# A change to a kernel

A Trainium2 kernel in Tile. Each change is traced through the code before it is run; then its result is given, and at the end why.

## The inputs

From the reference program:

~~~python
D_MODEL = 1024
BATCH = 1
SEQ = 2048
DEPTH = 1
D_MIX = 2 * D_MODEL
D_MLSTM = D_MIX // 2
NH_MLSTM = 8
DH_MLSTM = D_MLSTM // NH_MLSTM
MLSTM_CHUNK = 128
D_LRU = D_MIX - D_MLSTM
NB_LRU = 8
BS_LRU = D_LRU // NB_LRU
LRU_C = 8.0
CONV_W = 4
N_EXPERTS = 32
N_GROUPS = 8
EXPERTS_PER_GROUP = N_EXPERTS // N_GROUPS
TOP_K = 2
D_FF = D_MODEL // 2
MOE_BLOCK = 128
DEEPNORM_ALPHA = (2 * DEPTH) ** 0.25
DEEPNORM_BETA = (8 * DEPTH) ** -0.25
LN_EPS = 1e-5
N_IN = 4 * D_MLSTM + 2 * NH_MLSTM + 2 * D_LRU
IN_SPLITS = (2 * D_MLSTM, 3 * D_MLSTM, 4 * D_MLSTM, 4 * D_MLSTM + NH_MLSTM,
             4 * D_MLSTM + 2 * NH_MLSTM, 4 * D_MLSTM + 2 * NH_MLSTM + D_LRU)
kernel_name = "hymba_mlstm_rglru_deepnorm_grouped_moe"
~~~

The reference program's inputs, by name, type and shape:

~~~text
x: float32 [1, 2048, 1024]
c: float32 [1, 1024]
w_ada: float32 [1, 1024, 6144]
b_ada: float32 [1, 6144]
w_in: float32 [1, 1024, 6160]
b_in: float32 [1, 6160]
w_conv_m: float32 [1, 4, 2048]
b_conv_m: float32 [1, 2048]
mh_norm_g: float32 [1, 1024]
w_conv_r: float32 [1, 4, 1024]
b_conv_r: float32 [1, 1024]
w_a: float32 [1, 8, 128, 128]
b_a: float32 [1, 1024]
w_x: float32 [1, 8, 128, 128]
b_x: float32 [1, 1024]
lru_lambda: float32 [1, 1024]
lru_norm_g: float32 [1, 1024]
w_out: float32 [1, 2048, 1024]
w_router: float32 [1024, 32]
b_router: float32 [32]
w_gate: float32 [1, 32, 1024, 512]
w_up: float32 [1, 32, 1024, 512]
w_down: float32 [1, 32, 512, 1024]
ln_g: float32 [1, 2, 1024]
ln_b: float32 [1, 2, 1024]
~~~

## The kernel

This version passes the check below. Parts that the changes do not touch are left out, as marked.

~~~python
import math
import concourse.bass as bass
import concourse.tile as tile
from concourse import mybir
from concourse.masks import make_identity
F32 = mybir.dt.float32
F32R = mybir.dt.float32r
I32 = mybir.dt.int32
AF = mybir.ActivationFunctionType
ALU = mybir.AluOpType
PSUM = bass.MemoryType.PSUM
DRAM = bass.MemoryType.DRAM
P = 128
D = 1024
S = 2048
KD = D // P
NT = S // P
CH = 512
NCHUNK = S // CH
JC = CH // P
NH = 8
EPS = 1e-5
ALPHA = 2.0 ** 0.25
NE = 32
DFF = 512
BIG = 1e30
LROW = S // P * NE
GC0 = math.sqrt(2.0 / math.pi)
GC1 = GC0 * 0.044715
SQRT_DH = math.sqrt(128.0)
def bc(ap, shape):
    return ap.to_broadcast(shape)
class Slots:
    def __init__(self):
        self.n = 0
        self.pieces = {}
    def at(self, d, f):
        self.pieces.setdefault(self.n + d, []).append(f)
    def end(self):
        n = self.n
        self.n += 1
        for f in self.pieces.pop(n, []):
            f()
    def drain(self):
        while self.pieces:
            self.end()
def mixer_phase(tc, A, cn, y_dram, rows_dram, dec_dram, mods_dram):
    nc = tc.nc
    ident = cn["ident"]
    mask = cn["mask"]
    tri = cn["tri"]
    ones = cn["ones"]
    expm = cn["mhalf"]
    tiny = cn["tiny"]
    w_in = A["w_in"][0]
    import contextlib
    es = contextlib.ExitStack()
    with es:
        kp = es.enter_context(tc.tile_pool(name="kp", bufs=1, reuse_waits="tile"))
        sp = es.enter_context(tc.tile_pool(name="sp", bufs=4, reuse_waits="tile"))
        xp = es.enter_context(tc.tile_pool(name="xp", bufs=4, reuse_waits="tile"))
        ps = es.enter_context(tc.tile_pool(name="ps", bufs=1, space=PSUM, reuse_waits="tile"))
        start = tc.tile_pool(name="start", bufs=1, reuse_waits="tile")
        stp = start.__enter__()
        def mm(*a, **k):
            tc.keep_in_program_order(nc.tensor.matmul(*a, **k))
        def tpose(o, i, idn=ident):
            tc.keep_in_program_order(nc.tensor.transpose(o, i, idn))
        def X(shape=(P, D)):
            return xp.tile(list(shape), F32, tag="x", name="x")
        def T(tag, bufs=1, shape=(P, CH), dt=F32):
            return tp.tile(list(shape), dt, tag=tag, name=tag, bufs=bufs)
        def pacc():
            return ps.tile([P, CH], F32, tag="acc", name="acc", bufs=3)
        def ptr():
            return ps.tile([P, CH], F32, tag="tr", name="tr", bufs=2)
        stA = stp.tile([P, P], F32, name="stA")
# ... lines 78 to 83 left out
        def load_x(c):
            zt[c] = []
            for j in range(JC):
                x = X()
                r0 = c * CH + j * P
                nc.sync.dma_start(x, A["x"][0, r0:r0 + P, :])
                zt[c].append(x)
        def norm_x(c):
            for x in zt[c]:
                st = sp.tile([P, 2, 6], F32, tag="st", name="st")
                for i in range(2):
                    nc.vector.bn_stats(st[:, i, :], x[:, i * 512:(i + 1) * 512])
                mv = sp.tile([P, 2], F32, tag="mv", name="mv")
                nc.vector.bn_aggr(mv, st.rearrange("p a b -> p (a b)"))
                rs = sp.tile([P, 1], F32, tag="rs", name="rs")
                nc.vector.tensor_scalar(rs, mv[:, 1:2], EPS, None, ALU.add)
                nc.gpsimd.tensor_tensor(rs, rs, expm[:, 0:1], ALU.pow)
                nc.vector.tensor_scalar(x, x, mv[:, 0:1], rs, ALU.subtract, ALU.mult)
        load_x(0)
        wa_t = []
        for k in range(KD):
            wa = stp.tile([P, 2 * D], F32, tag="wa", name="wa", bufs=4)
            nc.sync.dma_start(wa, A["w_ada"][0, k * P:(k + 1) * P, 0:2 * D])
            wa_t.append(wa)
        stB = stp.tile([P, P], F32, name="stB")
# ... lines 109 to 114 left out
        colA = kp.tile([P, P], F32, name="colA")
        colB = kp.tile([P, P], F32, name="colB")
# ... lines 117 to 121 left out
        cc = kp.tile([P, KD], F32, name="cc")
        ch_ = sp.tile([P, KD], F32, tag="s8", name="ch_")
# ... lines 124 to 126 left out
        acc1 = stp.tile([P, 2 * D], F32, name="acc1")
        pm = kp.tile([P, 16], F32, name="pm")
# ... lines 129 to 142 left out
        sh1 = kp.tile([P, KD], F32, name="sh1")
        sc1 = kp.tile([P, KD], F32, name="sc1")
        nc.vector.tensor_add(sh1, pm[:, 0:8], colA[:, 104:112])
        nc.vector.scalar_tensor_tensor(sc1, pm[:, 8:16], 1.0, colA[:, 112:120], ALU.add, ALU.add)
        cwm = kp.tile([P, 64], F32, name="cwm")
        nc.vector.tensor_scalar(cwm, colA[:, 0:64], 0.5, None, ALU.mult)
        cbm = kp.tile([P, 16], F32, name="cbm")
        nc.vector.tensor_scalar(cbm, colB[:, 48:64], 0.5, None, ALU.mult)
        hbo = kp.tile([P, 8], F32, name="hbo")
# ... lines 152 to 154 left out
        hbg = kp.tile([P, 16], F32, name="hbg")
        nc.vector.tensor_scalar(hbg, colB[:, 72:88], 0.5, None, ALU.mult)
        def log1p_exp_neg_abs(x, z, p, w):
            nc.scalar.activation(z, x, AF.Abs)
            nc.scalar.activation(z, z, AF.Exp, scale=-1.0)
            nc.vector.tensor_scalar(p, z, 2.0, None, ALU.add)
            nc.vector.reciprocal(p, p)
            nc.vector.tensor_mul(z, z, p)
            nc.vector.tensor_mul(w, z, z)
            nc.vector.tensor_scalar(p, w, 1.0 / 17.0, None, ALU.mult)
            for q in (15, 13, 11, 9, 7, 5, 3):
                nc.vector.scalar_tensor_tensor(p, p, 1.0 / q, w, ALU.add, ALU.mult)
            nc.vector.scalar_tensor_tensor(z, p, 1.0, z, ALU.add, ALU.mult)
            nc.vector.tensor_scalar(z, z, 2.0, None, ALU.mult)
        lam = colA[:, 120:128]
        spz = kp.tile([P, 8], F32, name="spz")
        lp1 = sp.tile([P, 8], F32, tag="s8", name="lp1")
        lp2 = sp.tile([P, 8], F32, tag="s8", name="lp2")
# ... lines 173 to 175 left out
        sp2 = kp.tile([P, 8], F32, name="sp2")
        sp4 = kp.tile([P, 8], F32, name="sp4")
        nc.vector.tensor_scalar(sp2, spz, 2.0, None, ALU.mult)
        nc.vector.tensor_scalar(sp4, spz, -4.0, None, ALU.mult)
        cst = kp.tile([P, NH, 130], F32, name="cst")
        c4 = [None]
        hst = kp.tile([P, 8], F32, name="hst")
        halo = kp.tile([P, 24, 3], F32, name="halo")
# ... lines 184 to 186 left out
        for i in range(2):
            v_ = kp.tile([P, JC, 130], F32, name=f"vaug{i}")
            nc.gpsimd.memset(v_[:, :, 128:130], 1.0)
            vaug.append(v_)
        decb = kp.tile([P, 2, NH, JC], F32, name="decb")
        colsC = [kp.tile([P, JC, 24], F32, name=f"colsC{i}") for i in range(2)]
        gcar = kp.tile([NH, 1], F32, name="gcar")
        nc.gpsimd.memset(gcar, 0.0)
        bif = kp.tile([40, 1], F32, name="bif")
        nc.gpsimd.memset(bif, 0.0)
        stk = kp.tile([40, CH], F32, name="stk")
        nc.gpsimd.memset(stk, 0.0)
        wif = stp.tile([P, KD * 40], F32, name="wif").rearrange("p (k n) -> p k n", n=40)
        nc.gpsimd.memset(wif, 0.0)
        nc.sync.dma_start(wif[:, :, 0:8], w_in[:, 4096:4104].rearrange("(k p) n -> p k n", p=P))
        nc.sync.dma_start(wif[:, :, 32:40], w_in[:, 4104:4112].rearrange("(k p) n -> p k n", p=P))
        nc.sync.dma_start(bif[0:8], A["b_in"][0, 4096:4104].rearrange("(h o) -> h o", o=1))
        nc.sync.dma_start(bif[32:40], A["b_in"][0, 4104:4112].rearrange("(h o) -> h o", o=1))
        ifh = kp.tile([P, KD, 40], F32R, name="ifh")
        ifl = kp.tile([P, KD, 40], F32R, name="ifl")
        nc.scalar.activation(ifh, wif, AF.Copy)
        nc.vector.tensor_sub(ifl, wif, ifh.bitcast(F32))
        start.__exit__(None, None, None)
        tp = es.enter_context(tc.tile_pool(name="tp", bufs=1, reuse_waits="tile"))
        rp = es.enter_context(tc.tile_pool(name="rp", bufs=2, reuse_waits="tile"))
        wp = es.enter_context(tc.tile_pool(name="wp", bufs=5, reuse_waits="tile"))
        up = es.enter_context(tc.tile_pool(name="up", bufs=2, reuse_waits="tile"))
        uT = {}
        def emit_uT(c):
            uh = up.tile([P, KD, CH], F32R, tag="uh", name="uh")
            ul = up.tile([P, KD, CH], F32R, tag="ul", name="ul")
            uT[c] = (uh, ul)
            return [lambda ks=ks: emit_uT_k(c, ks) for ks in ((0, 1), (2, 3), (4, 5), (6, 7))]
        def emit_uT_k(c, ks):
            uh, ul = uT[c]
            for k in ks:
                t = ptr()
                for j in range(JC):
                    tpose(t[:, j * P:(j + 1) * P], zt[c][j][:, k * P:(k + 1) * P])
                u = T("th" if k % 2 else "y", 1 if k % 2 else 2)
                nc.scalar.activation(uh[:, k, :], t, AF.Identity, scale=sc1[:, k:k + 1], bias=sh1[:, k:k + 1])
                if c == 0 and k % 2 == 0:
                    nc.vector.tensor_scalar(u, t, sc1[:, k:k + 1], sh1[:, k:k + 1], ALU.mult, ALU.add)
                else:
                    nc.scalar.activation(u, t, AF.Identity, scale=sc1[:, k:k + 1], bias=sh1[:, k:k + 1])
                nc.vector.tensor_sub(ul[:, k, :], u, uh[:, k, :].bitcast(F32))
        LRU, HEAD = (4112, 5136), (0, 1024, 2048, 3072)
        order = [(LRU, 0), (LRU, 1), (HEAD, 0)] + [u for n in range(1, NH - 1) for u in ((HEAD, n), (LRU, n + 1))]
        order.append((HEAD, NH - 1))
        seq = [base + n * P for half in range(2) for bases, n in order for base in bases]
        wq = {}
        wstate = {"next": 0, "free": 5}
        def load_w(most=99):
            while wstate["free"] > 0 and wstate["next"] < min(len(seq), most):
                i = wstate["next"]
                col = seq[i]
                raw = rp.tile([P, KD, P], F32, tag="raw", name="raw")
                nc.sync.dma_start(raw, w_in[:, col:col + P].rearrange("(k p) n -> p k n", p=P))
                wh = wp.tile([P, KD, P], F32R, tag="wh", name="wh")
                wl = wp.tile([P, KD, P], F32R, tag="wl", name="wl")
                nc.scalar.activation(wh, raw, AF.Copy)
                nc.vector.tensor_sub(wl, raw, wh.bitcast(F32))
                wq[i] = (wh, wl)
                wstate["next"] += 1
                wstate["free"] -= 1
        def proj(wh, wl, c, m=P):
            uh, ul = uT[c]
            p = pacc()
            n = 0
            for k in range(KD):
                for a, b in ((wh, ul), (wh, uh), (wl, uh)):
                    mm(p[:m], a[:, k, :], b[:, k, :], start=(n == 0), stop=(n == 3 * KD - 1))
                    n += 1
            return p
        slots = Slots()
        at, end_slot = slots.at, slots.end
        def gates(c):
            p = proj(ifh, ifl, c, 40)
            ift = T("kw", 1)[0:40]
            nc.scalar.activation(ift, p[0:40], AF.Identity, bias=bif)
            cc_ = colsC[c % 2]
            r = {}
            def g1():
                t = ptr()[:, :JC * 40].rearrange("p (j n) -> p j n", n=40)
                for j in range(JC):
                    tpose(t[:, j, :], ift[:, j * P:(j + 1) * P], ident[:40, :40])
                r["i"] = t[:, :, 0:8]
                f = sp.tile([P, JC, NH], F32, tag="gf", name="gf", bufs=1)
                nc.vector.tensor_copy(f, t[:, :, 32:40])
                z, q, w = (sp.tile([P, JC, NH], F32, tag=x_, name=x_, bufs=1) for x_ in ("gz", "gq", "gw"))
                log1p_exp_neg_abs(f, z, q, w)
                nc.vector.scalar_tensor_tensor(f, f, 0.0, z, ALU.min, ALU.subtract)
                r["lf"] = f
            def g2():
                pb = ptr()[:, 480:480 + JC * NH].rearrange("p (j n) -> p j n", n=NH)
                mm(pb, tri, r["lf"], start=True, stop=True)
                ab = sp.tile([P, JC, 40], F32, tag="ab", name="ab", bufs=1)
                nc.vector.tensor_copy(ab[:, :, 8:40], bc(pb[:, :, None, :], [P, JC, 4, NH]))
                nc.vector.tensor_sub(ab[:, :, 0:8], r["i"], ab[:, :, 32:40])
                nc.vector.tensor_copy(cc_[:, :, 0:8], ab[:, :, 0:8])
                r["ab"] = ab
            def g3():
                t = ptr()
                for j in range(JC):
                    tpose(t[0:40, j * P:(j + 1) * P], r["ab"][:, j, :])
# ... lines 292 to 294 left out
                mp = sp.tile([NH, JC], F32, tag="mp", name="mp")
                nc.vector.tensor_copy(mp[:, 0:1], gcar)
                for j in range(JC):
                    js = slice(j * P, (j + 1) * P)
                    e_ = (j + 1) * P
                    nc.vector.tensor_tensor_scan(g[:, js], ones[0:NH], a[:, js], mp[:, j:j + 1], ALU.mult, ALU.max)
                    nxt = mp[:, j + 1:j + 2] if j < JC - 1 else gcar
                    nc.vector.tensor_add(nxt, g[:, e_ - 1:e_], b[:, e_ - 1:e_])
                g3_ = g.rearrange("h (j t) -> h j t", t=P)
                nc.sync.dma_start(rows_dram[0, :, c * CH:(c + 1) * CH], g)
                wi = T("y", 2)[0:NH]
                nc.vector.tensor_sub(wi.rearrange("h (j t) -> h j t", t=P), bc(mp[:, :, None], [NH, JC, P]), g3_)
                nc.scalar.activation(wi, wi, AF.Exp)
                nc.sync.dma_start(rows_dram[1, :, c * CH:(c + 1) * CH], wi)
                dc = sp.tile([NH, JC], F32, tag="dc", name="dc")
                nc.vector.tensor_sub(dc, mp, g[:, P - 1:CH:P])
                nc.scalar.activation(dc, dc, AF.Exp)
                nc.sync.dma_start(dec_dram[c], dc)
                nc.sync.dma_start(decb[:, c % 2], dec_dram[c:c + 1].to_broadcast([P, NH, JC]))
                nc.vector.tensor_sub(a.rearrange("h (j t) -> h j t", t=P),
                                     a.rearrange("h (j t) -> h j t", t=P), bc(g3_[:, :, P - 1:P], [NH, JC, P]))
                nc.scalar.activation(stk[0:8], a, AF.Exp)
                nc.vector.tensor_add(b, b, g)
                nc.scalar.activation(stk[32:40], b, AF.Exp, scale=-1.0)
            def g4():
                t = ptr()[:, :JC * 40].rearrange("p (j n) -> p j n", n=40)
                for j in range(JC):
                    tpose(t[:, j, :], stk[:, j * P:(j + 1) * P], ident[:40, :40])
                nc.vector.tensor_copy(cc_[:, :, 8:16], t[:, :, 0:8])
                nc.vector.tensor_scalar(cc_[:, :, 16:24], t[:, :, 32:40], SQRT_DH, None, ALU.mult)
            at(1, g1)
            at(4, g2)
            at(5, g3)
            at(7, g4)
            end_slot()
        def conv(x, w0, w1, w2, w3, bias, tag):
            y = T(tag, 2)
            nc.gpsimd.tensor_scalar(y, x[:, 0:CH], w0, bias, ALU.mult, ALU.add)
            for s_, w in ((1, w1), (2, w2), (3, w3)):
                op = nc.vector.scalar_tensor_tensor(y, x[:, s_:s_ + CH], w, y, ALU.mult, ALU.add)
            tc.keep_in_program_order(op)
            return y
        def evac_halo(p, hi, bias, tag):
            x = T(tag, 1, (P, CH + 4))
            nc.vector.tensor_copy(x[:, 0:3], halo[:, hi, :])
            nc.scalar.activation(x[:, 3:3 + CH], p, AF.Identity, bias=bias)
            nc.vector.tensor_copy(halo[:, hi, :], x[:, CH:CH + 3])
            return x
        def head(h, c, W):
            cc_ = colsC[c % 2]
            cs_ = slice(c * CH, (c + 1) * CH)
            va = vaug[c % 2]
            gB = T("gB", 2)
            nc.sync.dma_start(gB, rows_dram[0, h:h + 1, cs_].to_broadcast([P, CH]))
            wB = T("wB", 2)
            nc.sync.dma_start(wB, rows_dram[1, h:h + 1, cs_].to_broadcast([P, CH]))
            qk = {}
            for nm in ("q", "k"):
                p = proj(*W[nm][:2], c)
                W[nm][2]()
                n = h if nm == "q" else 8 + h
                xx = evac_halo(p, n, colB[:, n:n + 1], "x" + nm)
                y = conv(xx, cwm[:, n:n + 1], cwm[:, 16 + n:17 + n], cwm[:, 32 + n:33 + n],
                         cwm[:, 48 + n:49 + n], cbm[:, n:n + 1], "cv" + nm)
                th = T("th", 1)
# ... lines 360 to 387 left out
            def p1():
# ... lines 389 to 397 left out
                sc = ps.tile([P, CH], F32, tag="sc", name="sc", bufs=1)
# ... lines 399 to 402 left out
            def p2():
                for pr in range(JC // 2):
                    cu = ps.tile([P, 2, 130], F32, tag="pair", name="pair", bufs=2)
# ... lines 406 to 416 left out
            def p3():
                for pr in range(JC // 2):
                    nm_ = ps.tile([P, 2, 130], F32, tag="pair", name="pair", bufs=2)
# ... lines 420 to 426 left out
                    mv = sp.tile([P, 2, 2], F32, tag="mv2", name="mv2")
                    for jj in range(2):
                        st = sp.tile([P, 6], F32, tag="st1", name="st1")
                        nc.vector.bn_stats(st, nm_[:, jj, 0:P])
                        nc.vector.bn_aggr(mv[:, jj, :], st)
                    dd = sp.tile([P, 2], F32, tag="dd", name="dd")
# ... lines 433 to 442 left out
            def p4():
                t = ptr()
                for j in range(JC):
                    tpose(t[:, j * P:(j + 1) * P], hn[:, j * P:(j + 1) * P])
                y = T("y", 2)
                nc.vector.scalar_tensor_tensor(y, o, 1.0, t, ALU.add, ALU.mult)
                nc.sync.dma_start(y_dram[h, :, cs_], y)
            at(0, p1)
            at(1, p2)
            at(2, p3)
            at(4, p4)
            end_slot()
        def lru(b, c, W):
# ... lines 456 to 460 left out
            xx = evac_halo(p, 16 + b, colB[:, 32 + b:33 + b], "xr")
            w = lambda k: colA[:, 64 + 8 * k + b:65 + 8 * k + b]
            xc = conv(xx, w(0), w(1), w(2), w(3), colB[:, 64 + b:65 + b], "xc")
            end_slot()
# ... lines 465 to 473 left out
            nc.vector.scalar_tensor_tensor(g, g2, 1.0, g, ALU.add, ALU.mult)
            def q1():
                pr_ = pacc()
                mm(pr_, wab[:, 0, :], xc, start=True, stop=True)
# ... lines 478 to 483 left out
                t = T("l3", 1)
                nc.scalar.activation(t, thr, AF.Tanh, scale=sp2[:, b:b + 1], bias=sp2[:, b:b + 1])
                nc.scalar.activation(thr, thr, AF.Exp, scale=sp4[:, b:b + 1], bias=sp4[:, b:b + 1])
                nc.vector.scalar_tensor_tensor(t, thr, 1.0, t, ALU.add, ALU.mult)
                nc.gpsimd.tensor_scalar(thr, t, -1.0, 1.0, ALU.mult, ALU.add)
                nc.vector.scalar_tensor_tensor(t, t, 2.0, t, ALU.subtract, ALU.mult)
                nc.scalar.activation(t, t, AF.Sqrt, scale=-0.25, bias=tiny)
                nc.vector.scalar_tensor_tensor(thi, thi, 1.0, xc, ALU.add, ALU.mult)
                nc.vector.tensor_mul(thi, thi, t)
                nc.vector.tensor_tensor_scan(t, thr, thi, hst[:, b:b + 1], ALU.mult, ALU.add)
                nc.vector.tensor_copy(hst[:, b:b + 1], t[:, CH - 1:CH])
                nc.vector.tensor_mul(g, g, t)
            hn = T("hn", 1)
            def q2():
                t1 = ptr()
                for j in range(JC):
                    tpose(t1[:, j * P:(j + 1) * P], g[:, j * P:(j + 1) * P])
                nc.scalar.activation(hn, t1, AF.Square)
                ss = sp.tile([P, JC], F32, tag="ss", name="ss")
                nc.vector.tensor_reduce(ss, hn.rearrange("p (j e) -> p j e", e=P), mybir.AxisListType.X, ALU.add)
                nc.vector.tensor_scalar(ss, ss, 1.0 / P, 4.0 * EPS, ALU.mult, ALU.add)
                nc.gpsimd.tensor_tensor(ss, ss, expm[:, 0:JC], ALU.pow)
                nc.vector.tensor_mul(hn.rearrange("p (j e) -> p j e", e=P), t1.rearrange("p (j e) -> p j e", e=P),
                                     bc(ss[:, :, None], [P, JC, P]))
            def q3():
                t2 = ptr()
                for j in range(JC):
                    tpose(t2[:, j * P:(j + 1) * P], hn[:, j * P:(j + 1) * P])
                y = T("y", 2)
                nc.scalar.activation(y, t2, AF.Copy)
                nc.sync.dma_start(y_dram[8 + b, :, c * CH:(c + 1) * CH], y)
            at(1, q1)
            at(4, q2)
            at(6, q3)
            end_slot()
        def ada_part(i):
            acc = X()
            was = {}
            def load(k):
                if k < KD:
                    was[k] = X()
                    nc.sync.dma_start(was[k], A["w_ada"][0, k * P:(k + 1) * P, (2 + i) * D:(3 + i) * D])
            def step(k):
                load(k + 2)
                wa = was.pop(k)
                if k == 0:
                    op = nc.vector.tensor_scalar(acc, wa, cc[:, 0:1], None, ALU.mult)
                else:
                    op = nc.vector.scalar_tensor_tensor(acc, wa, cc[:, k:k + 1], acc, ALU.mult, ALU.add)
                tc.keep_in_program_order(op)
            def row():
                row = X()[0:1]
                nc.sync.dma_start(row, A["b_ada"][:, (2 + i) * D:(3 + i) * D])
                for q in range(2):
                    p = pacc()
                    mm(p[0:1], ones[:, 0:1], acc[:, q * CH:(q + 1) * CH], start=True, stop=True)
                    nc.vector.tensor_add(row[:, q * CH:(q + 1) * CH], row[:, q * CH:(q + 1) * CH], p[0:1])
                if i == 2:
                    nc.vector.tensor_scalar(row, row, 1.0, None, ALU.add)
                nc.sync.dma_start(mods_dram[i:i + 1], row)
            load(0)
            load(1)
            for k in range(KD):
                at(k, lambda k=k: step(k))
            at(KD, row)
        for f in emit_uT(0):
            f()
        load_w(2)
        load_x(1)
        load_w()
        norm_x(1)
        wi_ = [0]
        def take(names, last):
            W = {}
            for nm in names:
                i = wi_[0]
                wi_[0] += 1
                def done():
                    if last[0]:
                        wstate["free"] += 1
                        load_w()
                W[nm] = (*wq.pop(i), done)
            return W
        def unit(f, idx, cs, names):
            last = [False]
            W = take(names, last)
            for n, c in enumerate(cs):
                last[0] = (n == len(cs) - 1)
                yield
                f(idx, c, W)
        for half in range(2):
            cs = (2 * half, 2 * half + 1)
            for q, f in enumerate(emit_uT(1) if half == 0 else ()):
                at(min(q + 1, 3), f)
            gates(cs[0])
            for q, f in enumerate(emit_uT(3) if half == 1 else ()):
                at(q, f)
            two = [unit(lru, n, cs, ("x", "g")) for n in range(2)]
            for u in two + two:
                next(u)
            gates(cs[1])
            for u in two + two:
                next(u, None)
            for n, (bases, i) in enumerate(order[2:]):
                if bases is LRU:
                    units = unit(lru, i, cs, ("x", "g"))
                else:
                    units = unit(head, i, cs, ("q", "k", "v", "o"))
                for k, _ in enumerate(units):
                    if half == 0 and n == len(order) - 3 and k == 1:
                        for q, f in enumerate(emit_uT(2)):
                            at(q, f)
                if half == 0 and n in (2, 4, 6, 8):
                    ada_part(n // 2 - 1)
                if half == 0 and n == len(order) - 5:
                    load_x(2)
                    norm_x(2)
            if half == 0:
                load_x(3)
                norm_x(3)
        slots.drain()
def out_phase(tc, A, cn, y_dram, mods_dram, z_dram, u2_dram, lists):
    nc = tc.nc
    ident, ones, tri, expm, gcol = (cn[k] for k in ("ident", "ones", "tri", "mhalf", "gcol"))
    from contextlib import ExitStack
    with ExitStack() as es:
        kp = es.enter_context(tc.tile_pool(name="kp2", bufs=1, reuse_waits="tile"))
        xp = es.enter_context(tc.tile_pool(name="xp2", bufs=3, reuse_waits="tile"))
        tp = es.enter_context(tc.tile_pool(name="tp2", bufs=2, reuse_waits="tile"))
        sp = es.enter_context(tc.tile_pool(name="sp2", bufs=2, reuse_waits="tile"))
        rp = es.enter_context(tc.tile_pool(name="rp2", bufs=2, reuse_waits="tile"))
        wob = es.enter_context(tc.tile_pool(name="wob", bufs=1, reuse_waits="tile"))
        woa = es.enter_context(tc.tile_pool(name="woa", bufs=1, reuse_waits="tile"))
        ps = es.enter_context(tc.tile_pool(name="ps2", bufs=2, space=PSUM, reuse_waits="tile"))
        slots = Slots()
        def mm(*a, **k):
            tc.keep_in_program_order(nc.tensor.matmul(*a, **k))
        def tpose(o, i, idn=ident):
            tc.keep_in_program_order(nc.tensor.transpose(o, i, idn))
        woh = [None] * 16
        wol = [None] * 16
        for m in range(16):
            pool = wob if m < 2 else woa
            woh[m] = pool.tile([P, D], F32R, name=f"woh{m}")
            wol[m] = pool.tile([P, D], F32R, name=f"wol{m}")
        order = list(range(15, -1, -1))
        def X(name):
            return xp.tile([P, D], F32, tag="x", name=name)
        def load_wo(m):
            raw = X("raw")
            nc.sync.dma_start(raw, A["w_out"][0, m * P:(m + 1) * P, :])
            nc.scalar.activation(woh[m], raw, AF.Copy, scale=gcol[:, m:m + 1])
            nc.vector.scalar_tensor_tensor(wol[m], raw, gcol[:, m:m + 1], woh[m].bitcast(F32),
                                           ALU.mult, ALU.subtract)
        ysp = {}
        def load_y(t):
            hs = {}
            for q in (1, 0):
                raw = rp.tile([P, 8, P], F32, tag="yr", name="yr", bufs=2)
                nc.sync.dma_start(raw, y_dram[8 * q:8 * q + 8, :, t * P:(t + 1) * P].rearrange("k p t -> p k t"))
                h = rp.tile([P, 8, P], F32R, tag="yh", name="yh", bufs=3)
                lo = rp.tile([P, 8, P], F32R, tag="yl", name="yl", bufs=3)
                nc.scalar.activation(h, raw, AF.Copy)
                nc.vector.tensor_sub(lo, raw, h.bitcast(F32))
                hs[q] = (h, lo)
            ysp[t] = hs
# ... lines 650 to 655 left out
        for nm, src in (("g1", mods_dram[0:1]), ("sh2", mods_dram[1:2]), ("sc2", mods_dram[2:3]),
                        ("lg", A["ln_g"][0, 0:1]), ("lb", A["ln_b"][0, 0:1])):
            rowt[nm] = kp.tile([P, D], F32, name="row_" + nm)
# ... lines 659 to 661 left out
        wr = kp.tile([P, KD, NE], F32, name="wr")
        brow = kp.tile([P, NE], F32, name="brow")
        nc.sync.dma_start(wr, A["w_router"].rearrange("(k p) n -> p k n", p=P))
        nc.sync.dma_start(brow, A["b_router"].rearrange("(o n) -> o n", o=1).to_broadcast([P, NE]))
        it8 = kp.tile([P, 8], F32, name="it8")
        it32 = kp.tile([P, NE], F32, name="it32")
        nc.gpsimd.iota(it8, pattern=[[1, 8]], base=0, channel_multiplier=0, allow_small_or_imprecise_dtypes=True)
        nc.gpsimd.iota(it32, pattern=[[1, NE]], base=0, channel_multiplier=0, allow_small_or_imprecise_dtypes=True)
        it8b = kp.tile([P, 8], F32, name="it8b")
        it32b = kp.tile([P, NE], F32, name="it32b")
        nc.vector.tensor_scalar(it8b, it8, 64.0, None, ALU.add)
        nc.vector.tensor_scalar(it32b, it32, 64.0, None, ALU.add)
        macc = kp.tile([P, NE], F32, name="macc")
        nc.gpsimd.memset(macc, -1.0 / P)
        src = kp.tile([P, NT, 2, 2], F32, name="src")
        nc.gpsimd.iota(src[:, :, :, 0], pattern=[[P, NT], [0, 2]], base=-S, channel_multiplier=1,
                       allow_small_or_imprecise_dtypes=True)
        def rstd(mv, eps):
            rs = sp.tile([P, 1], F32, tag="rs", name="rs")
            nc.vector.tensor_scalar(rs, mv[:, 1:2], eps, None, ALU.add)
            nc.gpsimd.tensor_tensor(rs, rs, expm[:, 0:1], ALU.pow)
            return rs
        def stats(x, eps):
            st = sp.tile([P, 2, 6], F32, tag="st", name="st")
            for i in range(2):
                nc.vector.bn_stats(st[:, i, :], x[:, i * 512:(i + 1) * 512])
            mv = sp.tile([P, 2], F32, tag="mv", name="mv")
            nc.vector.bn_aggr(mv, st.rearrange("p a b -> p (a b)"))
            return mv, rstd(mv, eps)
        def project(t):
            x = X("x")
            nc.sync.dma_start(x, A["x"][0, t * P:(t + 1) * P, :])
            po = [ps.tile([P, CH], F32, tag=f"po{n}", name=f"po{n}", bufs=2) for n in range(2)]
            hs = ysp.pop(t)
            for i, m in enumerate(order):
                h, lo = hs[m // 8]
# ... lines 698 to 705 left out
                if i in (3, 7, 11):
                    slots.end()
            u = X("u2")
            for n in range(2):
# ... lines 710 to 720 left out
            r = {}
            slots.at(3, lambda: route1(t, u, r))
            slots.at(4, lambda: route2(t, r))
            slots.at(5, lambda: route3(t, r))
            slots.at(7, lambda: route4(t, r))
            slots.end()
        def route1(t, u, r):
            uT = tp.tile([P, KD, P], F32, tag="u2T", name="u2T", bufs=2)
            for q in range(2):
                pt = ps.tile([P, CH], F32, tag="tr", name="tr", bufs=2)
                for k in range(4):
                    kk = 4 * q + k
                    tpose(pt[:, k * P:(k + 1) * P], u[:, kk * P:(kk + 1) * P])
                nc.scalar.activation(uT[:, 4 * q:4 * q + 4, :], pt.rearrange("p (k t) -> p k t", t=P), AF.Copy)
            r["uT"] = uT
        def route2(t, r):
            pr = ps.tile([P, CH], F32, tag="rt", name="rt", bufs=2)
            for k in range(KD):
                mm(pr[:, 0:NE], r["uT"][:, k, :], wr[:, k, :], start=(k == 0), stop=(k == KD - 1))
            aff = sp.tile([P, NE], F32, tag="aff", name="aff")
            nc.scalar.activation(aff, pr[:, 0:NE], AF.Sigmoid)
            r["pr"], r["aff"] = pr, aff
        def route3(t, r):
            aff = r["aff"]
            sel = sp.tile([P, NE], F32, tag="sel", name="sel")
            nc.vector.tensor_add(sel, aff, brow)
            v = sel.rearrange("p (g b) -> p g b", b=2)
            hi = sp.tile([P, 16], F32, tag="hi", name="hi")
            lo = sp.tile([P, 16], F32, tag="lo", name="lo")
            nc.vector.tensor_max(hi, v[:, :, 0], v[:, :, 1])
            nc.vector.tensor_tensor(lo, v[:, :, 0], v[:, :, 1], ALU.min)
            h2 = hi.rearrange("p (g a) -> p g a", a=2)
            l2 = lo.rearrange("p (g a) -> p g a", a=2)
            gs = sp.tile([P, 8], F32, tag="gs", name="gs")
            g2 = sp.tile([P, 8], F32, tag="g2", name="g2")
            g3 = sp.tile([P, 8], F32, tag="g3", name="g3")
            nc.vector.tensor_max(gs, h2[:, :, 0], h2[:, :, 1])
            nc.vector.tensor_tensor(g2, h2[:, :, 0], h2[:, :, 1], ALU.min)
            nc.vector.tensor_max(g3, l2[:, :, 0], l2[:, :, 1])
            nc.vector.tensor_max(g2, g2, g3)
            nc.vector.tensor_add(gs, gs, g2)
            def first(vals, n, it, itb, tag, m=None):
                if m is None:
                    m = sp.tile([P, 1], F32, tag="m" + tag, name="m" + tag)
                c = sp.tile([P, n], F32, tag="c" + tag, name="c" + tag)
                nc.vector.tensor_reduce(m, vals, mybir.AxisListType.X, ALU.max)
                nc.vector.tensor_scalar(c, vals, m, -64.0, ALU.is_ge, ALU.mult)
                nc.vector.tensor_add(c, c, itb)
                nc.vector.tensor_reduce(m, c, mybir.AxisListType.X, ALU.min)
                nc.vector.tensor_scalar(c, it, m, None, ALU.is_equal)
                return c
            og = first(gs, 8, it8, it8b, "g")
            nc.vector.tensor_scalar(og, og, 1.0, BIG, ALU.subtract, ALU.mult)
            nc.vector.tensor_add(sel.rearrange("p (g e) -> p g e", e=4), sel.rearrange("p (g e) -> p g e", e=4),
                                 bc(og[:, :, None], [P, 8, 4]))
            places = sp.tile([P, 2], F32, tag="places", name="places")
# ... lines 777 to 779 left out
            M = sp.tile([P, NE], F32, tag="M", name="M")
            nc.vector.tensor_add(M, o1, o2)
            r["M"], r["o"], r["i"] = M, (o1, o2), places
            gt = sp.tile([P, 2], F32, tag="gt", name="gt")
            tmp = sp.tile([P, NE], F32, tag="tmp", name="tmp")
# ... lines 785 to 787 left out
            den = sp.tile([P, 1], F32, tag="den", name="den")
# ... lines 789 to 791 left out
        def route4(t, r):
# ... lines 793 to 795 left out
            q = sp.tile([P, 2], F32, tag="q", name="q")
            for j, o in enumerate(r["o"]):
                tmp = sp.tile([P, NE], F32, tag="tmp", name="tmp")
# ... lines 799 to 801 left out
            qi = sp.tile([P, 2], I32, tag="qi", name="qi")
            nc.vector.tensor_copy(qi, q)
            nc.vector.tensor_scalar(qi, qi, P - 1, None, ALU.bitwise_and)
            lo = sp.tile([P, 2], F32, tag="qlo", name="qlo")
            nc.vector.tensor_copy(lo, qi)
            ri = sp.tile([P, 2], I32, tag="ri", name="ri")
# ... lines 808 to 814 left out
        zero = tp.tile([P, D], F32, tag="u2T", name="zero", bufs=2)
# ... lines 816 to 819 left out
        for t in range(NT):
            if t + 1 < NT:
                load_y(t + 1)
            project(t)
        slots.drain()
        pc = ps.tile([P, CH], F32, tag="rt", name="rt", bufs=2)
        mm(pc[:, 0:NE], ones, macc, start=True, stop=True)
        nc.vector.tensor_scalar(cn["cnt"], pc[:, 0:NE], 1.0, None, ALU.add)
def moe_phase(tc, A, cn, u2_dram, lists, z_dram, mods_dram, nstat=4):
    nc = tc.nc
    ident, cnt = cn["ident"], cn["cnt"]
    SPL, LATE = 15, 9
    RAW, AHEAD = 39 - 2 * SPL, SPL - 12
    order = [4 * (i % 8) + i // 8 for i in range(NE)]
    from contextlib import ExitStack
    with ExitStack() as es:
        tp = es.enter_context(tc.tile_pool(name="tp3", bufs=1, reuse_waits="tile"))
        sp = es.enter_context(tc.tile_pool(name="sp3", bufs=1, reuse_waits="tile"))
        wp = es.enter_context(tc.tile_pool(name="wp3", bufs=SPL, reuse_waits="tile"))
        ps = es.enter_context(tc.tile_pool(name="ps3", bufs=3, space=PSUM, reuse_waits="tile"))
        keep = tc.keep_in_program_order
        def mm(*a, **k):
            keep(nc.tensor.matmul(*a, **k))
        def tpose(o, i, idn=ident):
            keep(nc.tensor.transpose(o, i, idn))
        def copy(o, i, scale=1.0):
            keep(nc.scalar.activation(o, i, AF.Copy, scale=scale))
        def sub(o, a, b):
            keep(nc.vector.tensor_sub(o, a, b))
# ... lines 849 to 851 left out
        def load(upto):
            while nload[0] < min(upto, 12 * NE):
                e, i = divmod(nload[0], 12)
                e = order[e]
                t = wp.tile([P, D], F32, tag="raw", name="raw", bufs=RAW)
# ... lines 857 to 864 left out
        def high(e, *ks):
            if e < NE:
                for i in ks:
                    i += 12 * e
                    h = wp.tile([P, D], F32R, tag="wh", name="wh", bufs=SPL)
                    copy(h, raws[i])
                    ws[i] = [h]
        def low(e, *ks):
            if e < NE:
                for i in ks:
                    i += 12 * e
                    lo = wp.tile([P, D], F32R, tag="wl", name="wl", bufs=SPL)
                    sub(lo, raws.pop(i), ws[i][0].bitcast(F32))
                    ws[i].append(lo)
                    load(i + 1 + RAW)
        NB = nstat * NE
        spare = sp.tile([P, 1], F32, name="spare")
        nc.gpsimd.iota(spare, pattern=[[0, 1]], base=S, channel_multiplier=1, allow_small_or_imprecise_dtypes=True)
        def entries(src, n, tag):
            ls = []
            for j in range(2):
                l = sp.tile([P, n, 2], F32, tag=f"l{j}" + tag, name=f"l{j}")
                (nc.sync, nc.scalar)[j].dma_start(l, src(j))
                ls.append(l)
            nc.vector.tensor_add(ls[0], ls[0], ls[1])
            rows = sp.tile([P, 2, n], I32, tag="rows" + tag, name="rows")
            nc.vector.tensor_scalar(rows[:, 1, :], ls[0][:, :, 0], spare, None, ALU.add)
            nc.vector.tensor_scalar(rows[:, 0, :], rows[:, 1, :], S - 1, None, ALU.bitwise_and)
            return rows, ls[0][:, :, 1]
        lv = [ls.rearrange("(p f) c -> p f c", p=P) for ls in lists]
        rows_b, gate_b = entries(lambda j: lv[j][:, 0:NB, :], NB, "")
        nblk = sp.tile([P, NE], I32, name="nblk", bufs=1)
        nc.vector.tensor_scalar(nblk, cnt, P - 1, None, ALU.add)
        nc.vector.tensor_scalar(nblk, nblk, 7, None, ALU.arith_shift_right)
        g2row = tp.tile([P, D], F32, name="g2row")
        nc.sync.dma_start(g2row, mods_dram[3:4].to_broadcast([P, D]))
        def gather(row, xg):
            keep(nc.gpsimd.indirect_dma_start(out=xg, out_offset=None, in_=u2_dram,
                                              in_offset=bass.IndirectOffsetOnAxis(ap=row, axis=0)))
            return xg
        def fetch(e, b, xg, v=""):
            i = b * NE + e
            return (gate_b[:, i:i + 1], rows_b[:, 1, i:i + 1]), gather(rows_b[:, 0, i:i + 1], xg), v
        def fetch_at(i, xg):
            rows, gate = entries(lambda j: lv[j][:, bass.ds(i, 1), :], 1, "d")
            return (gate, rows[:, 1, :]), gather(rows[:, 0, :], xg), "i"
        def turn(f):
            at, xg, v = f
            xh = tp.tile([P, KD, P], F32R, tag="xh" + v, name="xh", bufs=1)
            xl = tp.tile([P, KD, P], F32R, tag="xl" + v, name="xl", bufs=1)
            pts = {}
            def step(q):
                pt = ps.tile([P, CH], F32, tag="tr", name="tr", bufs=3)
                for k in range(4):
                    kk = 4 * q + k
                    tpose(pt[:, k * P:(k + 1) * P], xg[:, kk * P:(kk + 1) * P])
                pts[q] = pt.rearrange("p (k t) -> p k t", t=P)
            def out(q):
                k4 = slice(4 * q, 4 * q + 4)
                copy(xh[:, k4, :], pts[q])
                sub(xl[:, k4, :], pts[q], xh[:, k4, :].bitcast(F32))
            return (at, xh, xl), step, out
        def turned(f):
            t, step, out = turn(f)
            step(0)
            step(1)
            out(0)
            out(1)
            return t
        def block(e, f, nxt=None, first=False):
            (gate, row), xh, xl = f
            qs = slice(0, DFF // 2), slice(DFF // 2, DFF)
            parts = (xh, 0), (xl, 0), (xh, 1)
            def ffn(pp, i0, c, n, ks=range(KD)):
                a, b = parts[n]
                for k in ks:
                    w = ws[12 * e + i0 + k // 2][b]
                    mm(pp[:, 0:c.stop - c.start], a[:, k, :], w[:, (k % 2) * DFF + c.start:(k % 2) * DFF + c.stop],
                       start=(n == 0 and k == 0), stop=(n == 2 and k == KD - 1))
            def hid(q):
                keep(nc.vector.tensor_mul(th[:, qs[q]], th[:, qs[q]], pu[q][:, 0:DFF // 2]))
            def hid_t(q):
                for k in range(qs[q].start, qs[q].stop, P):
                    tpose(pth[:, k:k + P], th[:, k:k + P])
                copy(hh[:, qs[q]], pth[:, qs[q]])
                sub(hl[:, qs[q]], pth[:, qs[q]], hh[:, qs[q]].bitcast(F32))
            def down(k):
                dh, dl = ws[12 * e + 8 + k]
                ks = slice(k * P, (k + 1) * P)
                for a, b in ((hh, dh), (hh, dl), (hl, dh)):
                    for n in range(2):
                        mm(pd[n], a[:, ks], b[:, n * CH:(n + 1) * CH], start=(k == 0 and b is dh and a is hh),
                           stop=(k == 3 and a is hl))
            th = tp.tile([P, DFF], F32, tag="th", name="th")
            hh = tp.tile([P, DFF], F32R, tag="hh", name="hh")
            hl = tp.tile([P, DFF], F32R, tag="hl", name="hl")
# ... lines 961 to 964 left out
            pg, *pu = (lambda: [ps.tile([P, CH], F32, tag=t, name="pgu", bufs=n) for t, n in tags])()
            for ks in (range(4), range(4, KD)):
                for n in range(3):
                    ffn(pg, 0, slice(0, DFF), n, ks)
            keep(nc.scalar.activation(th, pg, AF.Silu))
            if first:
# ... lines 971 to 977 left out
            pth = ps.tile([P, CH], F32, tag="tr", name="tr", bufs=3)
# ... lines 979 to 987 left out
            pd = [ps.tile([P, CH], F32, tag="pd", name="pd", bufs=2) for _ in range(2)]
# ... lines 989 to 1005 left out
            yo = tp.tile([P, D], F32, tag="yo" if first else "yoi", name="yo")
            for n in range(2):
# ... lines 1008 to 1010 left out
                else:
                    keep(nc.vector.scalar_tensor_tensor(yo[:, ns], pd[n], gate, g2row[:, ns], ALU.mult, ALU.mult))
            return nxt, (yo, row, first and e + 1 < NE)
        def narrow(e, f):
            (gate, row), xg, v = f
            H = P // 2
            lo, hi = slice(0, H), slice(H, P)
            x2 = tp.tile([P, KD, P], F32R, tag="xh" + v, name="x2", bufs=1)
            part = tp.tile([P, D], F32, tag="xl" + v, name="part", bufs=1)[lo]
            gate2 = sp.tile([P, 1], F32, tag="gate2", name="gate2")
            copy(gate2[hi], gate[lo])
            def split(o, pt):
                copy(o[:, :, lo], pt)
                sub(o[:, :, hi], pt, o[:, :, lo].bitcast(F32))
            for k4 in (slice(0, 4), slice(4, 8)):
                pt = ps.tile([P, CH], F32, tag="tr", name="tr", bufs=3)[:, 0:4 * H]
# ... lines 1027 to 1029 left out
                split(x2[:, k4, :], pt.rearrange("p (k t) -> p k t", t=H))
            def ffn(pp, i0, c, mid=None):
                for k in range(KD):
                    if mid and k == 4:
                        mid()
                    for b in range(2):
                        w = ws[12 * e + i0 + k // 2][b]
                        mm(pp[:, 0:c.stop - c.start], x2[:, k, :], w[:, (k % 2) * DFF + c.start:(k % 2) * DFF + c.stop],
                           start=(k + b == 0), stop=(k + b == KD))
            def fold(o, pp, w):
                copy(w, pp[hi])
                keep(nc.vector.tensor_add(o, pp[lo], w))
            th = tp.tile([P, DFF], F32, tag="th", name="th")[lo]
            h2 = tp.tile([P, 4, P], F32R, tag="hh", name="h2")
            cs = slice(0, DFF // 2), slice(DFF // 2, DFF)
            pd = [ps.tile([P, CH], F32, tag="pd", name="pd", bufs=2) for _ in range(2)]
            def hid_t(q):
                pt = ps.tile([P, CH], F32, tag="tr", name="tr", bufs=3)
                for k in range(2):
                    c = (2 * q + k) * P
                    tpose(pt[:, k * H:(k + 1) * H], th[:, c:c + P], ident[lo, lo])
                split(h2[:, 2 * q:2 * q + 2, :], pt[:, 0:P].rearrange("p (k t) -> p k t", t=H))
            def down(k):
                for b in range(2):
                    for n in range(2):
                        mm(pd[n], h2[:, k, :], ws[12 * e + 8 + k][b][:, n * CH:(n + 1) * CH],
                           start=(k + b == 0), stop=(k + b == 4))
            for q, c in enumerate(cs):
                pg = ps.tile([P, CH], F32, tag="gui", name="pg", bufs=1)
                pu = ps.tile([P, CH], F32, tag="tr", name="pu", bufs=3)
                ffn(pg, 0, c)
                fold(th[:, c], pg[:, 0:DFF // 2], part[:, c])
                keep(nc.scalar.activation(th[:, c], th[:, c], AF.Silu))
                ffn(pu, 4, c, (lambda: hid_t(0)) if q else None)
                fold(part[:, c], pu[:, 0:DFF // 2], part[:, DFF + c.start:DFF + c.stop])
                keep(nc.vector.tensor_mul(th[:, c], th[:, c], part[:, c]))
# ... lines 1066 to 1070 left out
            yo = tp.tile([P, D], F32, tag="yoi", name="yo")[lo]
            for n in range(2):
                ns = slice(n * CH, (n + 1) * CH)
                copy(part[:, ns], pd[n][hi], scale=gate2[hi])
                keep(nc.vector.scalar_tensor_tensor(yo[:, ns], pd[n][lo], gate[lo], part[:, ns], ALU.mult, ALU.add))
            return yo, row[lo], True
        def store(o):
            yo, row, scale = o
            if scale:
                keep(nc.gpsimd.tensor_mul(yo, yo, g2row[0:yo.shape[0]]))
            keep(nc.gpsimd.indirect_dma_start(out=z_dram, out_offset=bass.IndirectOffsetOnAxis(ap=row, axis=0),
                                              in_=yo, in_offset=None, compute_op=ALU.add))
        def rows_tile(v=""):
            return tp.tile([P, D], F32, tag="xg" + v, name="xg", bufs=2 if v else 1)
# ... lines 1085 to 1089 left out
        for i in range(NE):
# ... lines 1091 to 1094 left out
            def both():
                f = fetch(order[i + 2], 0, xn) if i + 2 < NE else None
                store(o)
                return f
            def more(b, f, xs):
                with tc.If(n > b * P + P // 2) as wide:
# ... lines 1101 to 1120 left out
def last_phase(tc, A, cn, z_dram, out):
# ... lines 1122 to 1124 left out
    with ExitStack() as es:
        kp = es.enter_context(tc.tile_pool(name="kp4", bufs=1, reuse_waits="tile"))
        tp = es.enter_context(tc.tile_pool(name="tp4", bufs=6, reuse_waits="tile"))
        sp = es.enter_context(tc.tile_pool(name="sp4", bufs=4, reuse_waits="tile"))
        rowt = {}
        for nm, src in (("lg", A["ln_g"][0, 1:2]), ("lb", A["ln_b"][0, 1:2])):
            rowt[nm] = kp.tile([P, D], F32, name="row_" + nm)
            nc.sync.dma_start(rowt[nm], src.to_broadcast([P, D]))
        for t in range(NT):
            ts = slice(t * P, (t + 1) * P)
            x = tp.tile([P, D], F32, tag="x", name="x")
            nc.sync.dma_start(x, z_dram[ts, :])
            nmu = sp.tile([P, 1], F32, tag="nmu", name="nmu")
            ss = sp.tile([P, 1], F32, tag="ss", name="ss")
            junk = tp.tile([P, D], F32, tag="junk", name="junk", bufs=2)
            nc.scalar.activation(junk, x, AF.Copy, scale=-1.0 / D, accum_out=nmu)
            junk = tp.tile([P, D], F32, tag="junk", name="junk", bufs=2)
            nc.scalar.activation(junk, x, AF.Square, bias=nmu, accum_out=ss)
            rs = sp.tile([P, 1], F32, tag="rs", name="rs")
# ... lines 1144 to 1148 left out
def program(tc, A, out):
    from contextlib import ExitStack
    with ExitStack() as es:
        cp = es.enter_context(tc.tile_pool(name="cp", bufs=1, reuse_waits="tile"))
        dp = es.enter_context(tc.tile_pool(name="dp", bufs=1, space=DRAM))
        cn = consts(tc, cp)
        y_dram = dp.tile([16, P, S], F32, name="y_dram")
        rows_dram = dp.tile([2, NH, S], F32, name="rows_dram")
        dec_dram = dp.tile([NCHUNK, NH, JC], F32, name="dec_dram")
        mods_dram = dp.tile([4, D], F32, name="mods_dram")
        z_dram = dp.tile([S + P, D], F32, name="z_dram")
        u2_dram = dp.tile([S, D], F32, name="u2_dram")
        lists = [dp.tile([P * LROW, 2], F32, name=f"list{j}") for j in range(2)]
# ... lines 1162 to 1165 left out
def consts(tc, cp):
    nc = tc.nc
    cn = {}
    ident = cp.tile([P, P], F32, name="ident")
    make_identity(nc, ident)
    ones = cp.tile([P, P], F32, name="ones")
    nc.gpsimd.memset(ones, 1.0)
    mask = cp.tile([P, P], F32, name="mask")
# ... lines 1174 to 1176 left out
    tri = cp.tile([P, P], F32, name="tri")
# ... lines 1178 to 1180 left out
    mhalf = cp.tile([P, 8], F32, name="mhalf")
    nc.gpsimd.memset(mhalf, -0.5)
    tiny = cp.tile([P, 1], F32, name="tiny")
    nc.gpsimd.memset(tiny, 1e-34)
    cn["gcol"] = cp.tile([P, 16], F32, name="gcol")
    cn["cnt"] = cp.tile([P, NE], I32, name="cnt")
    cn.update(ident=ident, ones=ones, mask=mask, mhalf=mhalf, tiny=tiny)
    return cn
_INS = ["x", "c", "w_ada", "b_ada", "w_in", "b_in", "w_conv_m", "b_conv_m", "mh_norm_g", "w_conv_r", "b_conv_r",
        "w_a", "b_a", "w_x", "b_x", "lru_lambda", "lru_norm_g", "w_out", "w_router", "b_router",
        "w_gate", "w_up", "w_down", "ln_g", "ln_b"]
def kernel(**inputs):
# ... lines 1193 to 1197 left out
    for name in _INS:
        a = np.ascontiguousarray(inputs[name])
        arrays[f"in_{name}_dram"] = a
        A[name] = nc.dram_tensor(f"in_{name}_dram", a.shape, mybir.dt.from_np(a.dtype), kind="ExternalInput").ap()
    out = nc.dram_tensor("out_0_dram", (1, S, D), F32, kind="ExternalOutput").ap()
    with tile.TileContext(nc) as tc:
        program(tc, A, out)
    r = run_bass_kernel_spmd(nc, [arrays], core_ids=[0])
    return r.results[0]["out_0_dram"]
~~~

## The check

Each version is built for the chip and then run in the instruction-level simulator with its race detector on. The run must end, and the outputs must be finite and agree with the reference within bounds. A version can fail by a data race, a semaphore race, a deadlock, NaN or inf, wrong values, a read of memory that it has not written, or a refusal by the build. The simulator fills memory that was never written with NaN and refuses most reads of bytes that still belong to an earlier tile. Tile gives a tile its slot at its first write; tiles of one tag take their slots in the order in which the code first writes them, while other ready work may be reordered; a deadlock over slots is found when the kernel is built. The race detector takes semaphore waits and drains, with what follows from them, as order. Queue order serves between TensorE's matmuls and transposes, except in the row-tile case below; on another engine it does not order a compute instruction's write after an earlier compute instruction's read, whatever the distance. It also counts as data races, when nothing orders them, two engines on one PSUM bank and 32-partition quadrant, reads included; two matmuls from different row tiles of one tiling mode into one bank and quadrant; and two Pool instructions in which different Q7 cores both read or both write the same 16 partitions, the cores being counted from each operand's start partition. A wait on an engine's compute instruction covers its earlier compute instructions. Most reads of SBUF or PSUM bytes last written under another tensor's name are refused, padding included.

## Change 1, to the kernel above

~~~diff
--- before.py
+++ after.py
@@ -36,6 +36,9 @@
         self.pieces = {}
     def at(self, d, f):
         self.pieces.setdefault(self.n + d, []).append(f)
+    def mid(self):
+        for f in self.pieces.pop(self.n - 0.5, []):
+            f()
     def end(self):
         n = self.n
         self.n += 1
@@ -43,6 +46,7 @@
             f()
     def drain(self):
         while self.pieces:
+            self.mid()
             self.end()
 def mixer_phase(tc, A, cn, y_dram, rows_dram, dec_dram, mods_dram):
     nc = tc.nc
@@ -216,7 +220,7 @@
             uh = up.tile([P, KD, CH], F32R, tag="uh", name="uh")
             ul = up.tile([P, KD, CH], F32R, tag="ul", name="ul")
             uT[c] = (uh, ul)
-            return [lambda ks=ks: emit_uT_k(c, ks) for ks in ((0, 1), (2, 3), (4, 5), (6, 7))]
+            return [lambda k=k: emit_uT_k(c, (k,)) for k in range(KD)]
         def emit_uT_k(c, ks):
             uh, ul = uT[c]
             for k in ks:
@@ -257,6 +261,8 @@
                 for a, b in ((wh, ul), (wh, uh), (wl, uh)):
                     mm(p[:m], a[:, k, :], b[:, k, :], start=(n == 0), stop=(n == 3 * KD - 1))
                     n += 1
+                if k == KD // 2 - 1:
+                    slots.mid()
             return p
         slots = Slots()
         at, end_slot = slots.at, slots.end
@@ -325,7 +331,7 @@
             at(1, g1)
             at(4, g2)
             at(5, g3)
-            at(7, g4)
+            at(9, g4)
             end_slot()
         def conv(x, w0, w1, w2, w3, bias, tag):
             y = T(tag, 2)
@@ -512,9 +518,9 @@
                 y = T("y", 2)
                 nc.scalar.activation(y, t2, AF.Copy)
                 nc.sync.dma_start(y_dram[8 + b, :, c * CH:(c + 1) * CH], y)
-            at(1, q1)
-            at(4, q2)
-            at(6, q3)
+            at(1.5, q1)
+            at(4.5, q2)
+            at(6.5, q3)
             end_slot()
         def ada_part(i):
             acc = X()
@@ -574,10 +580,10 @@
         for half in range(2):
             cs = (2 * half, 2 * half + 1)
             for q, f in enumerate(emit_uT(1) if half == 0 else ()):
-                at(min(q + 1, 3), f)
+                at(0.5 + q / 2, f)
             gates(cs[0])
             for q, f in enumerate(emit_uT(3) if half == 1 else ()):
-                at(q, f)
+                at((q - 1) / 2, f)
             two = [unit(lru, n, cs, ("x", "g")) for n in range(2)]
             for u in two + two:
                 next(u)
@@ -592,7 +598,7 @@
                 for k, _ in enumerate(units):
                     if half == 0 and n == len(order) - 3 and k == 1:
                         for q, f in enumerate(emit_uT(2)):
-                            at(q, f)
+                            at(q / 2, f)
                 if half == 0 and n in (2, 4, 6, 8):
                     ada_part(n // 2 - 1)
                 if half == 0 and n == len(order) - 5:
~~~

### Trace

1. The diff, hunk by hunk.
 - `Slots` gains `mid()`, which pops key `self.n - 0.5`; `drain` calls it before `end`.
 - `emit_uT` returns eight one-`k` pieces (tags `tr`, `th`, `y`, tiles `uh`/`ul`, source `zt`).
 - `proj` calls `slots.mid()` after `k == 3`, inside an open accumulation in an `acc` bank.
 - `g4` goes from key +7 to +9 (`stk`, `cc_`, `tr`).
 - `q1`/`q2`/`q3` go from 1/4/6 to 1.5/4.5/6.5 (`acc`, `tr`, `xc`, `g`, `hn`).
 - The keys of `emit_uT(1)`, `(3)` and `(2)` become half steps.

2. Can a key be missed, so that `while self.pieces` never ends? `end` pops `n` and sets `self.n = n+1`; the next `mid` pops `n+0.5`. Halves are exact floats, and 1.0 hashes like 1, so `at(q / 2, f)` with even q meets the integer pop. A half key is met if a `proj` stands between two `end`s. `gates` and `lru` show one `end_slot` per projection. The inner `end_slot` calls of `head` are left out; the old `at(q, f)` for `uT[2]`, needed complete by the next `gates`, fits four slots per head call. `drain` alternates mid and end: at self.n = L it pops L-0.5, then L. `out_phase` has its own `Slots` with integer keys, so `mid` is empty there.

3. Slots of half 0: 0 is `gates(0)`; 1,2 lru0 c0; 3,4 lru1 c0; 5 `gates(1)`; 6,7 lru0 c1; 8,9 lru1 c1; then head 0 on 10-13 and 14-17. Half 1 repeats this from N.

4. `uT[1]` is registered at n=0: keys 0.5, 1, ..., 4. Key 0.5 runs in the projection of slot 1, key 4 in end 4. `gates(1)` reads `uT[1]` in slot 5. Half 1: `at((q - 1) / 2, f)` is called with self.n = N+1, so the keys are N+0.5 to N+4; the first is popped by the mid of slot N+1, and `gates(3)` is slot N+5. All written before they are read.

5. `uT[2]`: with M the first slot of the last head's second chunk, the keys are M to M+3.5. M+3.5 is popped with self.n = M+4, which is inside `gates(2)`, and that projection itself reads `uT[2]`. Is `k=7` read before it is written? The mid comes after the matmuls of k=0..3; the piece then writes `uh[:, 7, :]` and `ul[:, 7, :]`, and the k=7 matmuls follow in the code. Tile makes them wait for ScalarE and VectorE. The writes touch no part that k=0..3 read.

6. The same late piece reads `zt[2]`, while `load_x(3)` and `norm_x(3)` precede `gates(2)` in the code. `xp` has `bufs=4`, so all four `x` slots still belong to `zt[2]` when the new loads are written down. Overwrite or deadlock? A tile's release depends on all its accessors, the late transposes included, so the loads wait for them. The transposes need the first half of `gates(2)` on TensorE and earlier `uT[2]` pieces; none needs `zt[3]`. The first transposes of `zt[3]` come in slot N+1, after those of slot N. `norm_x(3)` has tags `st`, `mv`, `rs` with no other writer in the printed mixer, and its instructions are not under `keep_in_program_order`, so other VectorE and GpSimd work can go ahead. The chain is linear: delayed, without a cycle.

7. Does foreign work inside an open group harm the sum? `mid` writes to `tr` and, through `q1`, to other `acc` tiles. The banks add up to acc 3 + tr 2 + sc 1 + pair 2 = 8, one tile each. The Trainium skill on PSUM states that `first_mm` clears one bank's bits on the written quadrants, so the open bank keeps its bits. TensorE order also stands: matmuls are kept in program order.

8. `acc` has three slots: the open `p`, `pr_`, and probably one more in the unprinted middle of `q1` (two gates, `thr` and `thi`). The older tiles are evacuated by work written earlier, and `q1`'s by work not depending on the open `p`. No further slot is seen to be held, so the open tile does not block.

9. `q1` timing: lru0 c0 registers with self.n = 2, key 3.5, run in slot 4; lru1 c0 key 5.5, run in slot 6 before that slot's `conv`. The third `xc` (2 slots) is written after that, the fourth in slot 8. In a regular pair starting at s the `q1` calls run in slots s+3 and s+5, and the next LRU is far off. `hst` still sees c0 before c1.

10. `q2`, `g`: written in slots 2, 4, 7, 9; read at 6.5 (slot 7, before that slot's evacuation) and 8.5 (slot 9, likewise). Two tiles live at most. The lines that set `g`'s buffer count are left out.

11. `hn` has one slot. Key 8.5 holds, in append order, `q3` of lru0 c0, `q2` of lru1 c0, `q1` of lru0 c1: the old tile is read out before the new one is written. Against a head: `q3` of the second LRU chunk is at s+9.5, now behind `p3` at s+9. If the head's unprinted `hn` shares the tag, its first write waits for transposes in slot s+10. On TensorE those need only earlier work; the next `pair` write is `p2` at s+12. Again a delay.

12. `tr`: `g1` holds one tile from its key to `g2` (`r["i"]`), 1 to 4 and 6 to 9. Pieces between use the other slot one after another, each released inside its own piece: at 8.5 `t2` is evacuated to `y`, then `t1` is taken. At end 4 the `uT[1]` piece precedes `g2` by append order.

13. `g4` at +9: `stk` is one persistent tile. `gates(0)`: `g3` writes at 5, `g4` reads at 9; `gates(1)`'s `g3` writes at 10. The same distance holds in half 1. The first head starts in slot 10, after `cc_` is complete. For c1, `g4` runs at end 14, behind the q projection of head 0 c1. Does q need `cc_` columns 8:24? The lines are left out; those columns hold per-token factors in token-major layout, while the printed q path is channel-major with row broadcasts (`gB`, `wB`). Nothing printed reads them before the end of slot 14.

14. Weighing: the moves keep every printed write ahead of its read, the new accumulate interleaving stays in separate banks, and no key is lost. The riskiest new access is the transpose of `zt[2]` after `load_x(3)` in the code; a release that depends on all accessors closes it. What remains open is the unprinted part of `head` and `lru`. The forecast is that the version passes.

Verdict before the run: it passes the check (chance of passing: 80 in 100).

### Result

The version passed the check.

## Why change 1 passed

A near version read memory that it had not written, or went out of bounds:

~~~text
RuntimeError: Attempt to read data for sbuf tensor ul_458 (id: 113) accessed memory that's uninitialized
~~~

From that version to this one:

~~~diff
--- before.py
+++ after.py
@@ -581,8 +581,8 @@
             cs = (2 * half, 2 * half + 1)
             for q, f in enumerate(emit_uT(1) if half == 0 else ()):
-                at(1.5 + q / 2, f)
+                at(0.5 + q / 2, f)
             gates(cs[0])
             for q, f in enumerate(emit_uT(3) if half == 1 else ()):
-                at(0.5 + q / 2, f)
+                at((q - 1) / 2, f)
             two = [unit(lru, n, cs, ("x", "g")) for n in range(2)]
             for u in two + two:
~~~

The place that the near version breaks is the last piece of `uT[1]`: `proj` in `gates(1)` reads all eight `k`. A key K.0 runs in `end` of slot K, after that slot's projection, and a key K.5 runs in the `mid` of slot K+1.

With `at(0.5 + q / 2, f)`, registered at slot 0, the keys are 0.5 to 4. Key 4 runs in end 4, and `gates(1)` projects in slot 5. With `at((q - 1) / 2, f)`, registered at N+1, the keys are N+0.5 to N+4, and `gates(3)` is slot N+5.

In the near version, `at(1.5 + q / 2, f)` gives 1.5 to 5. `k=6` (4.5) is written in the mid of slot 5, just in time. `k=7` (5.0) runs only in end 5, after the matmuls that read it. The first operand pair is `(wh, ul)`, so `ul` is refused first, as the message says. Likely this is the tile of `uT[1]`. The near `uT[3]` keys, N+1.5 to N+5, have the same fault.

The code's key arithmetic decides the case; the message confirms the unwritten read. Tile orders conflicting accesses as the code writes them, so it cannot move a later write ahead of the read.

On a chip. No chip run of this version is shown, and a pass in the simulator leaves that open.

The trace in hindsight. The forecast was right. Step 4 decided it: `uT[1]` keys 0.5 to 4 against slot 5, and N+0.5 to N+4 against N+5, both recounted as correct. Step 5's M+3.5 piece, written inside the reading projection after `k == 3`, also holds and is the tightest case of the same kind. Steps 2, 8, 10, 11 and 13 rested partly on left-out lines of `head` and `lru`: the slots per head call, the third `acc` tile, the buffers of `g`, the head's `hn`, and the reader of `cc_`. The pass settles those doubts for the build and the simulator, along with step 6's delayed loads of `zt[3]`. The closing step named the `zt[2]` transposes as riskiest, while the near version broke at step 4's keys.

To carry over. When deferred pieces that fill a tile are rescheduled on slot keys, compute the last piece's key in each half and check that it runs before the first matmul that reads that part, counting an integer key as after its slot's projection and a half key as in the middle of the next.
